# A change to a kernel

A Trainium2 kernel in raw Bass. Each change is traced through the code before it is run; then its result is given, and at the end why.

## The inputs

From the reference program:

~~~python
D_MODEL = 1024
BATCH = 1
SEQ = 256
DEPTH = 1
CHUNK = 64
N_PREV_CHUNKS = 8
HEAD_DIM = 64
N_HEADS_A = 8
REL_CLIP = 128
N_HEADS_B = 8
N_KV_B = 2
N_IDX_HEADS = 8
IDX_DIM = 64
TOPK_MAX = 256
Q_BLOCK = 128
ROPE_THETA = 500000.0
ROT_DIM = HEAD_DIM // 4
D_FF = 2816
EPS = 1e-6
WIDTH_A = N_HEADS_A * HEAD_DIM
WIDTH_B = N_HEADS_B * HEAD_DIM
WIDTH_KV_B = N_KV_B * HEAD_DIM
SPLIT_SIZES = (WIDTH_A, WIDTH_A, WIDTH_A,
               WIDTH_B, WIDTH_KV_B, WIDTH_KV_B,
               N_IDX_HEADS * IDX_DIM, IDX_DIM,
               N_IDX_HEADS,
               D_MODEL, D_MODEL)
D_IN = sum(SPLIT_SIZES)
DEPTH_2 = 4
N_MIXERS = 3
SB_HEADS = 16
SB_HEAD_DIM = D_MODEL // SB_HEADS
SB_Q_BLOCK = 128
CONV_WIDTH = 3
GLA_HEADS = 4
GLA_DK = D_MODEL // 2
GLA_DV = D_MODEL
GLA_DK_HEAD = GLA_DK // GLA_HEADS
GLA_DV_HEAD = GLA_DV // GLA_HEADS
GLA_GATE_RANK = 16
GLA_GATE_NORMALIZER = 16.0
GLA_CHUNK = 64
D_FF_2 = 4 * D_MODEL
RMS_EPS = 1e-6
_drawn_inputs = setup_inputs
def setup_inputs(seed=0):
    out = dict(first_inputs(seed))
    for name, value in second_inputs(seed + 1).items():
        if name != "x":
            out[name + "_2"] = value
    return out
def setup_inputs(seed=0):
    import zlib
    import numpy as np
    out = dict(_drawn_inputs(seed))
    spreads = {}
    factors = {'n3_g': 3.928, 'gla_b_gate_2': 3.127, 'gla_head_norm_2': 6.81}
    for name, (base, spread) in spreads.items():
        noise = np.random.default_rng([zlib.crc32(name.encode()), seed]).standard_normal(out[name].shape)
        drawn = base * np.exp(spread * noise) if base else spread * noise
        out[name] = __import__('jax').numpy.asarray(drawn.astype(out[name].dtype))
    for name, factor in factors.items():
        out[name] = (out[name] * factor).astype(out[name].dtype)
    return out
~~~

## The kernel

This version passes the check below. Parts that the changes do not touch are left out, as marked.

~~~python
from contextlib import ExitStack
import numpy as np
import concourse.bass as bass
from concourse import mybir
F32 = mybir.dt.float32
F32R = mybir.dt.float32r
I32 = mybir.dt.int32
SIGN = -2 ** 31
ALU = mybir.AluOpType
ACT = mybir.ActivationFunctionType
AX_X = mybir.AxisListType.X
P = 128
SEQ = 256
NT = SEQ // P
D = 1024
KT = D // P
BANK = 512
PANELS = 4
PART = PANELS * BANK
EPS = 1e-6
# ... lines 21 to 47 left out
def stage_list():
    st = []
    def add(kind, **kw):
# ... lines 51 to 68 left out
    for s in st:
        s.update({"n_" + k: v for k, v in run.items()})
        kind = s["kind"]
        if kind in QK_BANKS:
# ... lines 73 to 93 left out
        if kind in ("branch", "mix_gla"):
            run["y"] += 1
        if kind in ("mix_sb", "mix_conv"):
            run["xt"] += 1
        if kind in ("out", "gated", "squared"):
            run["acc"] += 1
        if kind in ("out", "branch"):
# ... lines 101 to 111 left out
        elif kind in ("gated", "squared"):
            iters, downs = (FF1_ITERS, 1) if kind == "gated" else (FF2_ITERS, 2)
# ... lines 114 to 121 left out
    for before, s in zip(st, st[1:]):
# ... lines 123 to 141 left out
    at, places = s["n_part"], {}
# ... lines 143 to 157 left out
        kind, n = s["kind"], s["n_part"]
        if kind in ("gated", "squared"):
# ... lines 160 to 218 left out
def build(nc, x_in, x_turned, w_parts, gains, first_in, const_in, suffix_in, bias_line, conv_w, gla_low, gla_up, gla_b, out):
    STAGES, TOTAL = stage_list()
    with ExitStack() as ctx:
        def sb(name, shape, dt=F32):
            return ctx.enter_context(nc.sbuf_tensor(name, shape, dt))
        def sem(name):
            return ctx.enter_context(nc.semaphore(name))
# ... lines 226 to 235 left out
        gain = sb("gain", [P, D])
# ... lines 237 to 243 left out
        stat = sb("stat", [P, 10, 6])
        gstat = sb("gstat", [P, 8, 8])
# ... lines 246 to 249 left out
        ps = ctx.enter_context(nc.psum_tensor("ps", [P, 8, BANK], F32))
        ident, gcol = first[:, 0:P], first[:, P:P + TOTAL["column"] * KT]
        Y = arena[:, 0:2048].rearrange("p (t d) -> p t d", t=NT)
        R = arena[:, 2048:3072].rearrange("p (t f) -> p t f", t=NT)
        H = [arena[:, 3072:4096].rearrange("p (t f) -> p t f", t=NT), arena[:, 0:1024].rearrange("p (t f) -> p t f", t=NT)]
        JUNK = [arena[:, 2048:3072], arena[:, 3072:4096]]
        SUM_NORM, FINAL_NORM, ROW_NORM = 0, 2, 4
        RS, NEG_RS = 7, 8
        EG = arena[:, 4096:4608].rearrange("p (t f) -> p t f", t=NT)
        BIAS = arena[:, 4608:6656].rearrange("p (h k) -> p h k", h=8)
# ... lines 260 to 311 left out
        def acc_tile(t):
            return ps[:, 2 * t:2 * t + 2, :].rearrange("p b n -> p (b n)")
# ... lines 314 to 321 left out
        gain_in = sem("gain_in")
        first_in_sem = sem("first_in")
        gcol_in = sem("gcol_in")
# ... lines 325 to 330 stand in the diff
        low_gained = sem("low_gained")
        norm_ready = sem("norm_ready")
        bank0_squared = sem("bank0_squared")
        sum_ready = sem("sum_ready")
        offset_ready = sem("offset_ready")
        var_ready = sem("var_ready")
        root_ready = sem("root_ready")
# ... lines 338 to 343 left out
        acc_ready = sem("acc_ready")
# ... lines 345 to 364 left out
        dve_step = sem("dve_step")
# ... lines 366 to 426 left out
        state_ready = sem("state_ready")
        go_ready = sem("go_ready")
        swish_ready = sem("swish_ready")
# ... lines 430 to 435 stand in the diff
            return SMALL if mix["kind"] == "mix_ab" and BANK * j == C_SMALL else BANK
        def lin_bank(j, t):
            return 4 + 2 * (j % 2) + t
# ... lines 439 to 447 left out
        def swish_half(t, half):
            return (proj[:, t, half * BANK:(half + 1) * BANK],
                    proj[:, t, 2 * D + half * BANK:2 * D + (half + 1) * BANK])
        FREED = parts_freed(STAGES)
        COLUMNS = part_columns(STAGES, PARTS)
# ... lines 453 to 458 left out
        def wait_freed(eng, n):
            name, count = FREED[n]
            eng.wait_ge({"w_used": w_used, "job_done": job_done, "acc_ready": acc_ready, "br_ready": br_ready,
                         "br_tile": br_tile}[name], count)
        def acc_bank(s, t, c):
            return 2 * NT * (s["n_acc"] - 1) + 2 * t + c + 1
# ... lines 465 to 481 left out
        class Steps:
            def __init__(self, eng, s):
                self.eng, self.s, self.n = eng, s, 0
            def mark(self, ins):
                self.n += 1
                ins.then_inc(self.s, 1)
# ... lines 488 to 494 left out
        def _(sp):
            def load_part(n):
                if n >= LOS:
                    wait_freed(sp, n - LOS)
                if n == 0:
                    sp.dma_start(X_TURNED[:, 0:2, :], x_turned[:, 0:2, :]).then_inc(x_turned_in[0], 16)
                    for kk in range(2):
                        cols = slice(kk * BANK, (kk + 1) * BANK)
                        sp.dma_start(raw[0][:, cols], w_parts[0, :, cols]).then_inc(panel_in[kk], 16)
                    sp.dma_start(X_TURNED[:, 2:4, :], x_turned[:, 2:4, :]).then_inc(x_turned_in[1], 16)
                    sp.dma_start(raw[0][:, PART // 2:PART], w_parts[0, :, PART // 2:PART]).then_inc(raw_in[0], 16)
                    sp.dma_start(X_TURNED[:, 4:KT, :], x_turned[:, 4:KT, :]).then_inc(x_turned_in[2], 16)
                    return
                if n in (1, 2):
                    sp.dma_start(raw[n][:, 0:PART // 2], w_parts[n, :, 0:PART // 2]).then_inc(half_in[n - 1], 16)
                    sp.dma_start(raw[n][:, PART // 2:PART], w_parts[n, :, PART // 2:PART]).then_inc(raw_in[n], 16)
# ... lines 511 to 513 left out
            def load_gain(q):
                if q >= 1:
                    sp.wait_ge(gain_used, q)
                sp.dma_start(gain[:], gains[q:q + 1, :].to_broadcast([P, D])).then_inc(gain_in, 16)
            def load_x(t):
                sp.dma_start(x[:, t, :], x_in[t * P:(t + 1) * P, :]).then_inc(x_tile_in[t], 16)
            def load_tables():
                sp.dma_start(const[:], const_in).then_inc(const_sem, 16)
                sp.dma_start(SUFFIX_STAGE, suffix_in).then_inc(suffix_in_sem, 16)
                for dst, src in ((cw[:], conv_w), (wlow[:], gla_low), (wup[:], gla_up), (bgate[:], gla_b)):
                    sp.dma_start(dst, src).then_inc(small_sem, 16)
            before = {}
            for index, s in enumerate(STAGES):
                if s["kind"] == "bound" and s["add"] == "rms" or s["kind"] == "mix_gla":
                    weighted = [b for b in STAGES[:index] if b["kind"] in ("gated", "squared", "lin")][-1]
# ... lines 529 to 534 left out
            for index, s in enumerate(STAGES):
                kind = s["kind"]
                if kind in WEIGHTED:
                    for n in range(s["n_part"], STAGES[index + 1]["n_part"]):
                        if n in before:
                            load_gain(before[n])
                        if n in (2, 3):
                            load_x(n - 2)
                        if n == 5:
                            load_tables()
# ... lines 545 to 557 stand in the diff
            split = [0, 0]
            nc.scalar.add_instruction(mybir.InstLoadActFuncSet(
                name=nc.get_next_instruction_name(), act_func_set_id=EXP_LN_SET, engine=mybir.EngineType.Activation))
            act.dma_start(gcol, first_in[:, P:P + TOTAL["column"] * KT]).then_inc(gcol_in, 16)
            act.dma_start(ident, first_in[:, 0:P]).then_inc(first_in_sem, 16)
            def split_hi(n, kk):
# ... lines 564 to 567 left out
                if COLUMNS[n] is None:
                    nc.scalar.activation(whi[n % HIS][:], raw[n % LOS][:], ACT.Copy).then_inc(hi_ready, 1)
                else:
# ... lines 571 to 576 left out
                    cols = slice(kk * BANK, (kk + 1) * BANK)
                    nc.scalar.activation(whi[n % HIS][:, cols], raw[n % LOS][:, cols], ACT.Copy,
                                         scale=gcol[:, COLUMNS[n] + kk:COLUMNS[n] + kk + 1]).then_inc(hi_ready, 1)
            def hi_to(end, panels=0):
                while split[0] < PARTS and (split[0], split[1]) < (end, panels):
                    split_hi(split[0], split[1])
                    split[1] += 1
                    if COLUMNS[split[0]] is None or split[1] == PANELS:
                        split[0], split[1] = split[0] + 1, 0
            def root(st, c0, c1, var):
                act.wait_ge(var_ready, var + 1)
                step(nc.scalar.activation(st[:, 2, c0:c1], st[:, 1, c0:c1], ACT.Ln))
                nc.scalar.activation(st[:, 3, c0:c1], st[:, 2, c0:c1], ACT.Exp, scale=-0.5).then_inc(root_ready, 1)
            def ffn(s, gated):
                iters, kt, it0 = s["iters"], 2 * s["downs"], NT * s["n_it"]
                act0 = s["n_gt"] if gated else s["n_sq"]
                place = ffn_parts(s)
                def hidden_hi(i, t):
                    act.wait_ge(ht_ready, it0 + NT * i + t + 1)
                    nc.scalar.activation(hhi[:, t, hidden_slots(s, i), :], ps[:, hidden_bank(s, i, t), 0:kt * P].rearrange("p (k n) -> p k n", k=kt),
                                         ACT.Copy).then_inc(hhi_ready, 1)
                def activate(i, t, between=None):
# ... lines 599 to 603 left out
                    if gated:
                        nc.scalar.activation(EG[:, t, :], ps[:, bank, 0:FF1_STEP], ACT.Exp,
                                             scale=stat[:, NEG_RS, ROW_NORM + t:ROW_NORM + t + 1]).then_inc(gexp_ready, 1)
# ... lines 607 to 609 left out
                        nc.scalar.activation(EG[:, t, :], EG[:, t, :], ACT.Ln, bias=1.0).then_inc(glog_ready, 1)
# ... lines 611 to 613 left out
                        nc.scalar.activation(EG[:, t, :], EG[:, t, :], ACT.Exp, scale=-1.0).then_inc(sig_ready, 1)
                    else:
                        nc.scalar.activation(R[:, t, :], ps[:, bank, :], ACT.Relu,
                                             scale=stat[:, RS, ROW_NORM + t:ROW_NORM + t + 1]).then_inc(relu_ready, 1)
# ... lines 618 to 620 left out
                def turned_copy(i, u):
# ... lines 622 to 624 left out
                    nc.scalar.activation(LOWER[u], turned_banks(u, 1), ACT.Copy).then_inc(tcopy_ready, 1)
                def turned_hidden_hi(i, u):
                    act.wait_ge(tsq_ready, turned_count(s, i, u))
                    wait_freed(act, place["down", i - 2][-1])
                    nc.scalar.activation(HHI_T[:, turned_slots(i, u), :, :], turned_h(i, u), ACT.Copy).then_inc(thi_ready, 1)
                first = s["n_part"]
                kind_turned = s["kind"] in TURNED_KINDS
                if s["by_panel"]:
# ... lines 633 to 640 left out
                    nc.scalar.activation(suffix[:], SUFFIX_STAGE, ACT.Copy).then_inc(suffix_ready, 1)
# ... lines 642 to 648 left out
                if kind_turned:
                    act.wait_ge(row_ps, s["n_rows"] + 1)
                    nc.scalar.activation(ROW, ps[:, 3, 0:SEQ], ACT.Copy).then_inc(row_ready, 1)
                if kind_turned and not gated:
                    for i in range(2, iters):
                        after = place["down", i - 2][-1] + 1
                        if i == 2:
                            for j, t in ((0, 0), (0, 1), (1, 0)):
                                hidden_hi(j, t)
                            hi_to(after + 1)
                            hidden_hi(1, 1)
                        else:
                            hi_to(after + 1)
# ... lines 662 to 665 left out
                        hi_to(after + 4)
                    for u in range(2):
                        turned_hidden_hi(iters - 1, u)
                if kind_turned:
                    return
                for i in range(2, iters):
                    after = place["down", i - 2][-1] + 1
                    hi_to(after + (0 if gated and i == 2 else 2 if gated else 1))
                    activate(i, 0, lambda t: hidden_hi(0 if i == 2 else i - 1, t))
                    hi_to(after + (3 if gated else 2))
                    activate(i, 1)
# ... lines 677 to 685 stand in the diff
                tight = s["woven_kind"] in ("mix_ab", "mix_sb", "mix_gla")
                def evac(j, t):
                    act.wait_ge(norm_ready, s["norms"])
                    act.wait_ge(job_done, s["n_job"] + nth_job(j, t))
                    bank = lin_bank(2 if tight and j > 2 else j, t)
                    if job_width(mix, j) == SMALL:
                        pieces = ((C_KB, 0, 192), (C_KI + 64, 128, 64), (C_VB, 192, 136))
                    else:
                        pieces = ((j * BANK, 0, BANK),)
                    for column, at, width in pieces:
                        ins = nc.scalar.activation(proj[:, t, column:column + width], ps[:, bank, at:at + width], ACT.Copy,
                                                   scale=stat[:, RS, ROW_NORM + t:ROW_NORM + t + 1])
                    ins.then_inc(lin_evac if t == NT - 1 else lin_first, 1)
                if mix["kind"] == "mix_gla":
                    act.wait_ge(low_gained, 1)
                    nc.scalar.activation(WLOW_HI, WLOW_RAW, ACT.Copy).then_inc(wlow_hi_ready, 1)
                    nc.scalar.activation(WUP, wup[:], ACT.Copy).then_inc(wup_hi_ready, 1)
# ... lines 703 to 709 left out
            def turned_hi(s, t, half):
                b = 2 * t + half
                act.wait_ge(tr_ready, 4 * s["xt_tr"] + b + 1)
                nc.scalar.activation(xhi[:, 4 * half:4 * half + 4, t * P:(t + 1) * P],
                                     ps[:, b, :].rearrange("p (k n) -> p k n", k=4), ACT.Copy).then_inc(xhi_ready, 1)
            def squares(t, col):
                return nc.scalar.activation(JUNK[t], x[:, t, :], ACT.Square, scale=D ** -0.5, accum_out=stat[:, 0, col:col + 1])
            def first_bound(s, part):
                for b in range(KT // 2):
                    if b < 3:
                        act.wait_ge(x_turned_in[b], 16)
                    nc.scalar.activation(xhi[:, 2 * b:2 * b + 2, :], X_TURNED[:, 2 * b:2 * b + 2, :], ACT.Copy).then_inc(xhi_ready, 1)
# ... lines 722 to 724 left out
                for t in range(NT):
                    act.wait_ge(x_tile_in[t], 16)
                    ins = squares(t, ROW_NORM + t)
# ... lines 728 to 738 stand in the diff
                        nc.scalar.activation(JUNK[t][:, 0:BANK], ps[:, 2 * t, :], ACT.Square, scale=D ** -0.5,
                                             accum_out=stat[:, 0, c]).then_inc(bank0_squared, 1)
                        act.wait_ge(acc_ready, acc_bank(s, t, 1))
                        nc.scalar.activation(JUNK[t][:, BANK:D], ps[:, 2 * t + 1, :], ACT.Square, scale=D ** -0.5,
                                             accum_out=stat[:, 9, c]).then_inc(sum_ready, 1)
                        act.wait_ge(sum_ready, s["n_chain"] + t + 1)
                        act.wait_ge(offset_ready, NT * s["n_rms"] + t + 1)
                        step(nc.scalar.activation(stat[:, 2, c], stat[:, 9, c], ACT.Ln, bias=stat[:, 6, c]))
                        nc.scalar.activation(stat[:, 3, c], stat[:, 2, c], ACT.Exp, scale=-0.5).then_inc(root_ready, 1)
                    if s["final"]:
                        act.wait_ge(x_half, x_updates(s, t) - 2)
                        squares(t, FINAL_NORM + t).then_inc(sum_ready, 1)
                        root(stat, FINAL_NORM + t, FINAL_NORM + t + 1, s["n_var"] + t)
                    if s["turn"]:
                        hi_to(part + (4 if t == 1 else 3 if s["final"] else 2))
                        for half in range(2):
                            turned_hi(s, t, half)
                        ins = squares(t, ROW_NORM + t)
                        if t == NT - 1:
                            ins.then_inc(sum_ready, 1)
# ... lines 759 to 761 left out
            def copy_t(base, b, scale=1.0, dst=None):
                act.wait_ge(qk_tr, base + b + 1)
                d = dst if dst is not None else arena[:, b * BANK:(b + 1) * BANK]
                return nc.scalar.activation(d, ps[:, b % 4, :], ACT.Copy, scale=scale).then_inc(qk_act, 1)
            def ab_copy(b):
                act.wait_ge(qk_tr, b + 1)
                nc.scalar.activation(arena[:, b * BANK:(b + 1) * BANK], ps[:, AB_BANKS[b], :], ACT.Copy).then_inc(qk_act, 1)
            def ab_relu(p):
# ... lines 770 to 774 left out
                nc.scalar.activation(REL[p % 2], ps[:, b:b + 2, 0:SPAN], ACT.Relu, scale=0.125).then_inc(ix_relu, 1)
            def ab_exp(e):
                act.wait_ge(nmax_ready, e + 1)
                for r in range(2):
                    for t, (a, b) in enumerate(((256, 384), (0, 256))):
                        c = 2 * t + r
                        ins = nc.scalar.activation(PAIR[e % 4][:, r, a:b], PAIR[e % 4][:, r, a:b], ACT.Exp, scale=-1.0,
                                                   bias=unit_stat[:, 0, e % 4, c:c + 1],
                                                   accum_out=unit_stat[:, 1, e % 4, c:c + 1])
                ins.then_inc(p_exp, 1)
            def ab_turned(e):
                act.wait_ge(ptr_ready, e + 1)
                nc.scalar.activation(PAIR[e % 4], ps[:, 2:4, 0:SPAN], ACT.Copy).then_inc(pt_ready, 1)
            def ab_o_hi(e):
                act.wait_ge(pv_ready, e + 1)
                nc.scalar.activation(OHI[:, e, :], ps[:, 6 + e % 2, 0:SEQ], ACT.Copy).then_inc(o_hi_ready, 1)
            def ab_gate(s, step_of, of_b, t):
# ... lines 792 to 797 left out
                else:
                    nc.scalar.activation(g, g, ACT.Exp, scale=-1.0).then_inc(gate_b_ready if of_b else gate_a_ready, 1)
# ... lines 800 to 910 left out
            def sb_o_hi(s, b):
                act.wait_ge(sbpv_ready, 8 * s["n_sb"] + 2 * b + 2)
                nc.scalar.activation(xhi[:, 2 * b:2 * b + 2, :], ps[:, mixed_bank(b), :].rearrange("p (k n) -> p k n", k=2),
                                     ACT.Copy).then_inc(xhi_ready, 1)
# ... lines 915 to 963 left out
            def conv_copy(s, b):
                act.wait_ge(qk_tr, s["n_qk"] + b + 1)
                nc.scalar.activation(HT[:, 2 * b:2 * b + 2, 2:258], ps[:, b, :].rearrange("p (k n) -> p k n", k=2),
                                     ACT.Copy).then_inc(qk_act, 1)
            def conv_tap(s, pair):
# ... lines 969 to 972 left out
                for k in (2 * pair, 2 * pair + 1):
                    nc.scalar.activation(AC[:, k, :], HT[:, k, 0:256], ACT.Copy, scale=cw[:, k, 0:1]).then_inc(tap0_ready, 1)
            def conv_hi(b):
                act.wait_ge(conv_ready, b + 1)
                nc.scalar.activation(xhi[:, 2 * b:2 * b + 2, :], AC[:, 2 * b:2 * b + 2, :], ACT.Copy).then_inc(xhi_ready, 1)
# ... lines 978 to 1006 left out
            def gla_gates():
# ... lines 1008 to 1010 left out
                nc.scalar.activation(GL, GL, ACT.Ln, bias=1.0).then_inc(gl_ready, 1)
            def gla_decays():
# ... lines 1013 to 1015 left out
                nc.scalar.activation(Q_SLOTS[:, :, 2, :], Q_SLOTS[:, :, 2, :], ACT.Exp, scale=1.0 / 16.0).then_inc(gx_ready, 1)
                act.wait_ge(gdiff_ready, 2)
                nc.scalar.activation(GKS, GKS, ACT.Exp, scale=1.0 / 16.0).then_inc(gx_ready, 1)
                act.wait_ge(gdiff_ready, 3)
                nc.scalar.activation(GQX, GQX, ACT.Exp, scale=1.0 / 16.0).then_inc(gx_ready, 1)
            def gla_keys_copy():
                act.wait_ge(kn_ps, 1)
                act.wait_ge(qk_scaled, 1)
                nc.scalar.activation(GKN, ps[:, 0, :], ACT.Copy).then_inc(kn_sb, 1)
            def gla_swish(s, t, half):
# ... lines 1026 to 1030 left out
                nc.scalar.activation(e, e, ACT.Exp, scale=-1.0).then_inc(swish_ready, 1)
            def gla_squares(t):
                act.wait_ge(go_ready, t + 1)
                for h in range(4):
                    ins = nc.scalar.activation(SQUARES, acc_tile(t)[:, h * 256:(h + 1) * 256], ACT.Square, scale=256.0 ** -0.5,
                                               accum_out=gstat[:, 0, 4 * t + h:4 * t + h + 1])
                    if h < 3:
                        step(ins)
                ins.then_inc(sum_ready, 1)
            def gla_root(s, t):
                root(gstat, 4 * t, 4 * t + 4, s["n_var"] + t)
            def gla_lin(s, part0, evac):
                act.wait_ge(low_ready, 1)
                nc.scalar.activation(LOW_ROW, ps[0:96, 1, 0:SEQ], ACT.Copy)
                nc.scalar.activation(LOW, ps[0:96, 0, SEQ:2 * SEQ], ACT.Copy).then_inc(rms_row, 1)
                hi_to(part0 + 8, 1)
                act.wait_ge(low_scaled, 1)
                nc.scalar.activation(LOW_SPLIT, LOW, ACT.Copy).then_inc(low_hi_ready, 1)
# ... lines 1049 to 1055 left out
                gla_decays()
                hi_to(part0 + 11)
                evac(3, 0)
# ... lines 1059 to 1065 stand in the diff
                hi_to(part0 + 13)
                gla_swish(s, 0, 0)
                hi_to(part0 + 14)
                evac(4, 1)
                gla_swish(s, 1, 0)
                hi_to(part0 + 15)
                gla_squares(0)
# ... lines 1073 to 1086 stand in the diff
                kind = s["kind"]
                if kind == "bound":
                    bound(s, STAGES[index + 1]["n_part"])
                elif kind == "gated":
                    ffn(s, True)
                elif kind == "squared":
# ... lines 1093 to 1106 left out
        def _(dve):
            step = Steps(dve, dve_step)
            split = [0, 0]
            def split_lo(n, kk):
# ... lines 1111 to 1114 left out
                else:
                    cols = slice(kk * BANK, (kk + 1) * BANK)
# ... lines 1117 to 1121 left out
            def lo_to(end, panels=0):
                while split[0] < PARTS and (split[0], split[1]) < (end, panels):
                    split_lo(split[0], split[1])
                    split[1] += 1
                    if COLUMNS[split[0]] is None or split[1] == PANELS:
                        split[0], split[1] = split[0] + 1, 0
            def mean_square(st, c0, c1, chain):
                dve.wait_ge(sum_ready, chain + 1)
                nc.vector.tensor_scalar(st[:, 1, c0:c1], st[:, 0, c0:c1], EPS, None, ALU.add).then_inc(var_ready, 1)
            def newton(st, c0, c1, chain):
                dve.wait_ge(root_ready, chain + 1)
                step(nc.vector.tensor_tensor(st[:, 4, c0:c1], st[:, 3, c0:c1], st[:, 3, c0:c1], ALU.mult))
                step(nc.vector.tensor_tensor(st[:, 5, c0:c1], st[:, 4, c0:c1], st[:, 1, c0:c1], ALU.mult))
                step(nc.vector.tensor_scalar(st[:, 6, c0:c1], st[:, 5, c0:c1], -0.5, 1.5, ALU.mult, ALU.add))
                step(nc.vector.tensor_tensor(st[:, RS, c0:c1], st[:, 6, c0:c1], st[:, 3, c0:c1], ALU.mult))
            def wait_gain(q):
                dve.wait_ge(gain_in, 16 * (q + 1))
            def turned_lo_half(s, t, half):
                dve.wait_ge(xhi_ready, 4 * s["xt"] + 2 * t + half + 1)
                part = (slice(None), slice(4 * half, 4 * half + 4), slice(t * P, (t + 1) * P))
# ... lines 1142 to 1146 left out
            def first_bound(s, part):
# ... lines 1148 to 1152 left out
                lo_to(part + 3)
                c = slice(ROW_NORM, ROW_NORM + NT)
                mean_square(stat, ROW_NORM, ROW_NORM + NT, s["n_chain"])
# ... lines 1156 to 1161 stand in the diff
                    first_bound(s, part)
                    return
                def halves(update):
# ... lines 1165 to 1170 stand in the diff
                                                              in1=x[:, t, cols], op0=ALU.mult, op1=ALU.add)
                    def plus_normed_sum(cols, half):
                        return nc.vector.scalar_tensor_tensor(out=x[:, t, cols], in0=Y[:, t, cols],
                                                              scalar=stat[:, 4, SUM_NORM + t:SUM_NORM + t + 1],
                                                              in1=x[:, t, cols], op0=ALU.mult, op1=ALU.add)
                    def normed(cols, half):
                        return nc.vector.scalar_tensor_tensor(out=x[:, t, cols], in0=x[:, t, cols],
                                                              scalar=stat[:, RS, FINAL_NORM + t:FINAL_NORM + t + 1],
                                                              in1=gain[:, cols], op0=ALU.mult, op1=ALU.mult)
                    def gained(half):
                        cols = slice(half * BANK, (half + 1) * BANK)
                        return nc.vector.scalar_tensor_tensor(out=Y[:, t, cols], in0=ps[:, 2 * t + half, :], scalar=-0.5,
                                                              in1=gain[:, cols], op0=ALU.mult, op1=ALU.mult)
                    if s["add"] == "rms":
                        c = slice(SUM_NORM + t, SUM_NORM + t + 1)
                        wait_gain(q)
                        dve.wait_ge(bank0_squared, NT * s["n_rms"] + t + 1)
                        nc.vector.tensor_scalar(stat[:, 6, c], stat[:, 0, c], EPS, None, ALU.add).then_inc(offset_ready, 1)
                        step.mark(gained(0))
                        dve.wait_ge(offset_ready, NT * s["n_rms"] + t + 1)
                        dve.wait_ge(sum_ready, chain + 1)
                        if t < NT - 1:
                            step.mark(gained(1))
                        else:
                            gained(1).then_inc(gain_used, 1)
                        step(nc.vector.tensor_tensor(stat[:, 1, c], stat[:, 9, c], stat[:, 6, c], ALU.add))
                        dve.wait_ge(root_ready, chain + 1)
# ... lines 1198 to 1207 left out
                    if s["final"]:
# ... lines 1209 to 1212 left out
                        dve.wait_ge(x_half, x_updates(s, t) - 2)
# ... lines 1214 to 1221 left out
                if s["turn"]:
# ... lines 1223 to 1226 left out
                    nc.vector.tensor_scalar(stat[:, NEG_RS, c], stat[:, RS, c], -1.0, None, ALU.mult).then_inc(norm_ready, 1)
            def ffn(s, gated):
                iters, kt, it0, gt0 = s["iters"], 2 * s["downs"], NT * s["n_it"], s["n_gt"]
                place = ffn_parts(s)
                def hidden_lo(i, t):
                    dve.wait_ge(hhi_ready, it0 + NT * i + t + 1)
                    part = (slice(None), t, hidden_slots(s, i), slice(None))
                    nc.vector.tensor_tensor(hlo[part], ps[:, hidden_bank(s, i, t), 0:kt * P].rearrange("p (k n) -> p k n", k=kt),
                                            hhi[part].bitcast(F32), ALU.subtract).then_inc(hlo_ready, 1)
# ... lines 1236 to 1247 left out
                def turned_sum(i, u):
                    dve.wait_ge(tcopy_ready, turned_count(s, i, u))
                    nc.vector.tensor_tensor(LOWER[u], turned_banks(u, 0), LOWER[u], ALU.add).then_inc(tsum_ready, 1)
# ... lines 1251 to 1267 left out
                if kind_turned and not gated:
                    lo_to(first + 8)
                    for i in range(2, iters):
                        after = place["down", i - 2][-1] + 1
# ... lines 1272 to 1308 left out
                for i in range(2, iters):
                    after = place["down", i - 2][-1] + 1
                    lo_to(after + (0 if gated and i == 2 else 2 if gated else 1))
                    for t in range(NT):
                        hidden_lo(0 if i == 2 else i - 1, t)
                    gate(i, 0)
                    lo_to(after + (3 if gated else 2))
                    gate(i, 1)
# ... lines 1317 to 1325 stand in the diff
                if mix["kind"] == "mix_gla":
                    dve.wait_ge(wlow_hi_ready, 1)
                    nc.vector.tensor_tensor(WLOW_LO, WLOW_RAW, WLOW_HI.bitcast(F32), ALU.subtract).then_inc(wlow_lo_ready, 1)
                    dve.wait_ge(wup_hi_ready, 1)
# ... lines 1330 to 1333 left out
            def copy_t(base, b, scale=1.0, dst=None):
                dve.wait_ge(qk_tr, base + b + 1)
                d = dst if dst is not None else arena[:, b * BANK:(b + 1) * BANK]
                if scale == 1.0:
                    nc.vector.tensor_copy(d, ps[:, b % 4, :]).then_inc(qk_dve, 1)
                else:
                    nc.vector.tensor_scalar(d, ps[:, b % 4, :], scale, None, ALU.mult).then_inc(qk_dve, 1)
# ... lines 1341 to 1380 left out
            def ab_biased(e):
# ... lines 1382 to 1386 left out
                if e < 4:
                    bias = BIAS[:, 2 * e:2 * e + 2, :]
                    nc.vector.scalar_tensor_tensor(out=PAIR[e % 4][:, :, 0:256], in0=ps[:, 0:2, 0:256], scalar=-0.125,
                                                   in1=bias[:, :, 255::-1], op0=ALU.mult, op1=ALU.subtract)
                    nc.vector.scalar_tensor_tensor(out=PAIR[e % 4][:, :, 256:384], in0=ps[:, 0:2, 256:384], scalar=-0.125,
                                                   in1=bias[:, :, 127::-1], op0=ALU.mult, op1=ALU.subtract).then_inc(biased, 1)
# ... lines 1393 to 1418 left out
            def branch_sum(t, half):
                step.wait()
                cols = slice(half * BANK, (half + 1) * BANK)
# ... lines 1422 to 1638 left out
            def gla_decays():
# ... lines 1640 to 1643 left out
                nc.vector.tensor_tensor(Q_SLOTS[:, :, 2, :], CHUNKS[:, :, 3, :], last[:, :, 2, :].to_broadcast([P, 4, 64]),
                                        ALU.add).then_inc(gdiff_ready, 1)
# ... lines 1646 to 1649 left out
                nc.vector.tensor_tensor(K_SLOTS[:, :, 1, :], K_SLOTS[:, :, 0, :], last[:, :, 1, :].to_broadcast([P, 4, 64]),
                                        ALU.add).then_inc(gdiff_ready, 1)
# ... lines 1652 to 1671 left out
            def gla_normed(t, half):
                for h in (2 * half, 2 * half + 1):
                    ins = nc.vector.scalar_tensor_tensor(
                        out=Y[:, t, h * 256:(h + 1) * 256], in0=acc_tile(t)[:, h * 256:(h + 1) * 256],
                        scalar=gstat[:, RS, 4 * t + h:4 * t + h + 1], in1=gain[:, h * 256:(h + 1) * 256],
                        op0=ALU.mult, op1=ALU.mult)
                    if (t, h) != (NT - 1, 3):
                        step.mark(ins)
                if (t, half) == (NT - 1, 1):
                    ins.then_inc(gain_used, 1)
            def gla_swished(s, t, half):
                if (t, half) == (NT - 1, 1):
                    dve.wait_ge(gain_used, s["n_gain"] + 1)
                else:
                    step.wait()
                dve.wait_ge(swish_done, (1, 3, 2, 4)[2 * t + half])
                cols = slice(half * BANK, (half + 1) * BANK)
                nc.vector.tensor_tensor(Y[:, t, cols], Y[:, t, cols], swish_half(t, half)[0], ALU.mult).then_inc(y_ready, 1)
# ... lines 1690 to 1725 left out
            def mix_gla(s, part0):
                turn = s["then"]
                lo_to(part0 + 3)
                wait_gain(s["n_gain"])
                gla_norm(s, 0)
                gla_normed(0, 0)
                gla_swished(s, 0, 0)
# ... lines 1733 to 1747 stand in the diff
                kind = s["kind"]
                if kind == "bound":
                    bound(s, STAGES[index + 1]["n_part"])
                elif kind == "gated":
                    ffn(s, True)
                elif kind == "squared":
# ... lines 1754 to 1767 left out
        def _(pool):
# ... lines 1769 to 1774 left out
            def squared(s):
# ... lines 1776 to 1787 left out
            def mix_ab(s):
                for t in range(NT):
# ... lines 1790 to 1796 left out
                    nc.gpsimd.tensor_tensor(v[:, :, 0:16], ROPE_A, ROPE_B, ALU.add).then_inc(rope_done, 1)
# ... lines 1798 to 1811 left out
            def mix_gla(s):
# ... lines 1813 to 1825 left out
                for i, (t, half) in enumerate(((0, 0), (1, 0), (0, 1), (1, 1))):
                    pool.wait_ge(swish_ready, i + 1)
                    e, g = swish_half(t, half)
# ... lines 1829 to 1835 stand in the diff
                elif kind == "mix_sb":
                    mix_sb(s)
                elif kind == "mix_conv":
                    for half in range(2):
                        cols = slice(half * BANK, (half + 1) * BANK)
                        for t in range(NT):
                            pool.wait_ge(lin_evac if t == NT - 1 else lin_first, s["n_lin"] - 3 + half)
                            nc.gpsimd.tensor_tensor(proj[:, t, cols], proj[:, t, cols], proj[:, t, D + half * BANK:D + (half + 1) * BANK],
# ... lines 1844 to 1847 left out
        def _(pe):
# ... lines 1849 to 1913 left out
            def ffn(s, gated):
                iters, downs, it0 = s["iters"], s["downs"], NT * s["n_it"]
# ... lines 1916 to 1971 left out
                def down_block(i, j, kk, t, c, first):
# ... lines 1973 to 1976 left out
                    if last:
                        ins.then_inc(acc_ready, 1)
# ... lines 1979 to 2448 left out
            def conv_out(s, mix):
                n0, nxt = s["n_part"], s["turn_next"]
                def rows(t, c, ks):
                    for k in ks:
# ... lines 2453 to 2464 left out
                        if k == KT - 1:
                            ins.then_inc(acc_ready, 1)
# ... lines 2467 to 2528 left out
            def gla_update(s):
                pe.wait_ge(kn_sb, 1)
                pe.wait_ge(qk_act, s["n_qka"] + 2)
                pe.wait_ge(qk_dve, s["n_qkd"] + 2)
                pe.wait_ge(lin_first, s["n_lin"] - 2)
                for h in range(4):
                    ins = nc.tensor.matmul(ps[:, 2 + h // 2, (h % 2) * 256:(h % 2 + 1) * 256], GKN[:, h * P:(h + 1) * P],
                                           proj[:, 0, D + h * 256:D + (h + 1) * 256], start=True, stop=True)
                ins.then_inc(upd_ready, 1)
# ... lines 2538 to 2547 left out
            def gla_from_state():
                for h in range(4):
                    ins = nc.tensor.matmul(acc_tile(1)[:, h * 256:(h + 1) * 256], GQI[:, h * 256 + 64:h * 256 + 192],
                                           STATE[:, h * 256:(h + 1) * 256], start=False, stop=(h % 2 == 1))
                ins.then_inc(go_ready, 1)
            def gla_between(s, j, t, k):
# ... lines 2554 to 2561 left out
                elif at == (2, 1, 7):
                    gla_turn(s, 2)
                    gla_turn(s, 3)
                elif at == (4, 0, 7):
# ... lines 2566 to 2578 stand in the diff
                    gla_within(s, 0)
                elif at == (5, 0, 5):
# ... lines 2581 to 2587 stand in the diff
                def rows(t, c, ks):
                    for k in ks:
                        n = n0 + 2 * c + k // 4
                        if t == 0 and k % 4 == 0:
# ... lines 2592 to 2603 left out
                        if k == KT - 1:
                            ins.then_inc(acc_ready, 1)
# ... lines 2606 to 2647 left out
        both = np.concatenate([gate.reshape(D, FF1_ITERS, 1, FF1_STEP), up.reshape(D, FF1_ITERS, 1, FF1_STEP)], 2)
# ... lines 2649 to 2697 left out
~~~

## The check

Each version is built for the chip and then run in the instruction-level simulator with its race detector on. The run must end, and the outputs must be finite and agree with the reference within bounds. A version can fail by a data race, a semaphore race, a deadlock, NaN or inf, wrong values, a read of memory that it has not written, or a refusal by the build. The simulator fills memory that was never written with NaN and refuses most reads of bytes that still belong to an earlier tile.

## Change 1, to the kernel above

~~~diff
--- before.py
+++ after.py
@@ -325,6 +325,9 @@
         x_turned_in = [sem("x_turned_in0"), sem("x_turned_in1"), sem("x_turned_in2")]
         panel_in = [sem("panel_in0"), sem("panel_in1")]
         warm_ready = sem("warm_ready")
+        scale_ready = sem("scale_ready")
+        last_scaled = sem("last_scaled")
+        last_summed = sem("last_summed")
         half_in = [sem("half_in1"), sem("half_in2")]
         gain_used = sem("gain_used")
         x_half = sem("x_half")
@@ -430,6 +433,8 @@
         swish_done = sem("swish_done")
         out_done = sem("out_done")
         GAINS, PARTS = TOTAL["gain"], TOTAL["part"]
+        RIGHT = slice(768, D)
+        LAST_PIECES = (slice(0, 384), slice(384, 768))
         def up_bank(i, t):
             return (6 if i == 1 else 4) + t
         def job_width(mix, j):
@@ -545,13 +550,13 @@
                         load_part(n)
                 elif kind == "store":
                     sp.wait_ge(x_half, s["n_x"] - s["last_updates"] * (NT - 1))
-                    for t in range(NT):
-                        for half in range(2):
-                            cols = slice(half * BANK, (half + 1) * BANK)
-                            if t == NT - 1:
-                                sp.wait_ge(x_half, s["n_x"] - 1 + half)
-                            sp.dma_start(out[t * P:(t + 1) * P, cols], x[:, t, cols]).then_inc(out_done, 16)
-                    sp.wait_ge(out_done, 32 * NT)
+                    for half in range(2):
+                        cols = slice(half * BANK, (half + 1) * BANK)
+                        sp.dma_start(out[0:P, cols], x[:, 0, cols]).then_inc(out_done, 16)
+                    for half, cols in enumerate(LAST_PIECES):
+                        sp.wait_ge(x_half, s["n_x"] - 1 + half)
+                        sp.dma_start(out[P:2 * P, cols], x[:, 1, cols]).then_inc(out_done, 16)
+                    sp.wait_ge(out_done, 32 * NT + 16)
         @block.scalar
         def _(act):
             step = Steps(act, act_step)
@@ -677,9 +682,12 @@
                     if i == 2:
                         for t in range(NT):
                             hidden_hi(1, t)
-                    hi_to(after + 4)
-                for t in range(NT):
-                    hidden_hi(iters - 1, t)
+                    if i < iters - 1:
+                        hi_to(after + 4)
+                hi_to(after + 3, 1)
+                hidden_hi(iters - 1, 0)
+                hi_to(after + 4)
+                hidden_hi(iters - 1, 1)
             def lin(s):
                 jobs, part0 = 2 * s["doubles"], s["n_part"]
                 mix = s["woven"]
@@ -728,11 +736,30 @@
                     hi_to(part + 3, t)
                 ins.then_inc(sum_ready, 1)
                 root(stat, ROW_NORM, ROW_NORM + NT, s["n_var"])
+            def last_tile(s):
+                t, c = NT - 1, slice(SUM_NORM + NT - 1, SUM_NORM + NT)
+                act.wait_ge(acc_ready, acc_bank(s, t, 0))
+                nc.scalar.activation(JUNK[t][:, 0:BANK], ps[:, 2 * t, :], ACT.Square, scale=D ** -0.5,
+                                     accum_out=stat[:, 0, c]).then_inc(bank0_squared, 1)
+                act.wait_ge(acc_ready, acc_bank(s, t, 1))
+                nc.scalar.activation(JUNK[t][:, BANK:D], ps[:, 2 * t + 1, :], ACT.Square, scale=D ** -0.5,
+                                     accum_out=stat[:, 9, c]).then_inc(sum_ready, 1)
+                act.wait_ge(sum_ready, s["n_chain"] + t + 1)
+                act.wait_ge(offset_ready, NT * s["n_rms"] + t + 1)
+                step(nc.scalar.activation(stat[:, 2, c], stat[:, 9, c], ACT.Ln, bias=stat[:, 6, c]))
+                nc.scalar.activation(stat[:, 3, c], stat[:, 2, c], ACT.Exp, scale=-0.5).then_inc(root_ready, 1)
+                act.wait_ge(scale_ready, 1)
+                nc.scalar.activation(Y[:, t, RIGHT], Y[:, t, RIGHT], ACT.Copy, scale=stat[:, 4, c]).then_inc(last_scaled, 1)
+                act.wait_ge(last_summed, 1)
+                act.dma_start(out[t * P:(t + 1) * P, RIGHT], x[:, t, RIGHT]).then_inc(out_done, 16)
             def bound(s, part):
                 if s["add"] is None:
                     first_bound(s, part)
                     return
                 for t in range(NT):
+                    if s["then"]["kind"] == "store" and t == NT - 1:
+                        last_tile(s)
+                        continue
                     if s["add"] == "rms":
                         c = slice(SUM_NORM + t, SUM_NORM + t + 1)
                         act.wait_ge(acc_ready, acc_bank(s, t, 0))
@@ -1059,7 +1086,8 @@
                 for a in range(4):
                     act.wait_ge(gdiff_ready, 4 + a)
                     nc.scalar.activation(GK[a], GK[a], ACT.Exp, scale=1.0 / 16.0).then_inc(gx_ready, 1)
-                evac(3, 1)
+                    if a == 1:
+                        evac(3, 1)
                 hi_to(part0 + 12)
                 evac(4, 0)
                 gla_keys_copy()
@@ -1073,14 +1101,14 @@
                 gla_root(s, 0)
                 evac(5, 0)
                 gla_swish(s, 0, 1)
+                turned_hi(s["then"], 0, 0)
                 gla_squares(1)
-                turned_hi(s["then"], 0, 0)
                 evac(5, 1)
             def mix_gla(s, part0):
+                gla_root(s, 1)
                 turned_hi(s["then"], 0, 1)
                 hi_to(part0 + 4)
                 gla_swish(s, 1, 1)
-                gla_root(s, 1)
                 for half in range(2):
                     turned_hi(s["then"], 1, half)
             for index, s in enumerate(STAGES):
@@ -1156,6 +1184,27 @@
                 lo_to(part + 3, 1)
                 newton(stat, ROW_NORM, ROW_NORM + NT, s["n_chain"])
                 nc.vector.tensor_scalar(stat[:, NEG_RS, c], stat[:, RS, c], -1.0, None, ALU.mult).then_inc(norm_ready, 1)
+            def last_tile(s, chain):
+                t, c = NT - 1, slice(SUM_NORM + NT - 1, SUM_NORM + NT)
+                def gained(cols):
+                    step.mark(nc.vector.scalar_tensor_tensor(out=Y[:, t, cols], in0=acc_tile(t)[:, cols], scalar=-0.5,
+                                                             in1=gain[:, cols], op0=ALU.mult, op1=ALU.mult))
+                dve.wait_ge(bank0_squared, NT * s["n_rms"] + t + 1)
+                nc.vector.tensor_scalar(stat[:, 6, c], stat[:, 0, c], EPS, None, ALU.add).then_inc(offset_ready, 1)
+                gained(slice(0, BANK))
+                dve.wait_ge(offset_ready, NT * s["n_rms"] + t + 1)
+                dve.wait_ge(sum_ready, chain + 1)
+                gained(slice(BANK, D))
+                step(nc.vector.tensor_tensor(stat[:, 1, c], stat[:, 9, c], stat[:, 6, c], ALU.add))
+                dve.wait_ge(root_ready, chain + 1)
+                step(nc.vector.scalar_tensor_tensor(out=stat[:, 5, c], in0=stat[:, 3, c], scalar=stat[:, 1, c],
+                                                    in1=stat[:, 3, c], op0=ALU.mult, op1=ALU.mult))
+                nc.vector.scalar_tensor_tensor(out=stat[:, 4, c], in0=stat[:, 5, c], scalar=-3.0,
+                                               in1=stat[:, 3, c], op0=ALU.add, op1=ALU.mult).then_inc(scale_ready, 1)
+                dve.wait_ge(scale_ready, 1)
+                for cols in LAST_PIECES:
+                    nc.vector.scalar_tensor_tensor(out=x[:, t, cols], in0=Y[:, t, cols], scalar=stat[:, 4, c],
+                                                   in1=x[:, t, cols], op0=ALU.mult, op1=ALU.add).then_inc(x_half, 1)
             def bound(s, part):
                 chain, q = s["n_chain"], s["n_gain"]
                 if s["add"] is None:
@@ -1165,6 +1214,9 @@
                     for half in range(2):
                         update(slice(half * BANK, (half + 1) * BANK), half).then_inc(x_half, 1)
                 for t in range(NT):
+                    if s["then"]["kind"] == "store" and t == NT - 1:
+                        last_tile(s, chain)
+                        continue
                     def plus_scaled_sum(cols, half):
                         dve.wait_ge(acc_ready, acc_bank(s, t, half))
                         return nc.vector.scalar_tensor_tensor(out=x[:, t, cols], in0=acc_tile(t)[:, cols], scalar=s["add"],
@@ -1317,9 +1369,12 @@
                     if i == 2:
                         for t in range(NT):
                             hidden_lo(1, t)
-                    lo_to(after + 4)
-                for t in range(NT):
-                    hidden_lo(iters - 1, t)
+                    if i < iters - 1:
+                        lo_to(after + 4)
+                lo_to(after + 3, 1)
+                hidden_lo(iters - 1, 0)
+                lo_to(after + 4)
+                hidden_lo(iters - 1, 1)
             def lin(s):
                 jobs, part0 = 2 * s["doubles"], s["n_part"]
                 mix = s["woven"]
@@ -1733,15 +1788,14 @@
                 gla_normed(0, 1)
                 turned_lo_half(turn, 0, 0)
                 gla_swished(s, 0, 1)
-                dve.wait_ge(sum_ready, s["n_chain"] + 2)
                 mean_square(gstat, 4, 8, s["n_chain"] + 1)
+                newton(gstat, 4, 8, s["n_chain"] + 1)
                 turned_lo_half(turn, 0, 1)
+                gla_normed(1, 0)
                 lo_to(part0 + 4)
-                newton(gstat, 4, 8, s["n_chain"] + 1)
-                for half in range(2):
-                    gla_normed(1, half)
-                for half in range(2):
-                    gla_swished(s, 1, half)
+                gla_swished(s, 1, 0)
+                gla_normed(1, 1)
+                gla_swished(s, 1, 1)
                 for half in range(2):
                     turned_lo_half(turn, 1, half)
             for index, s in enumerate(STAGES):
@@ -1829,7 +1883,11 @@
                     nc.gpsimd.tensor_tensor(e, e, g, ALU.mult).then_inc(swish_done, 1)
             for s in STAGES:
                 kind = s["kind"]
-                if kind == "squared":
+                if kind == "store":
+                    pool.wait_ge(last_scaled, 1)
+                    nc.gpsimd.tensor_tensor(x[:, NT - 1, RIGHT], Y[:, NT - 1, RIGHT], x[:, NT - 1, RIGHT], ALU.add
+                                            ).then_inc(last_summed, 1)
+                elif kind == "squared":
                     squared(s)
                 elif kind == "mix_ab":
                     mix_ab(s)
@@ -2566,13 +2624,13 @@
                     gla_cross()
                 elif at == (4, 1, 0):
                     gla_keys_turn(s)
-                elif at == (4, 1, 3):
+                elif at == (4, 1, 4):
                     gla_diagonal(0)
-                elif at == (4, 1, 4):
+                elif at == (4, 1, 5):
                     gla_diagonal(1)
-                elif at == (4, 1, 5):
+                    gla_update(s)
+                elif at == (4, 1, 6):
                     gla_diagonal(2)
-                    gla_update(s)
                 elif at == (4, 1, 7):
                     gla_diagonal(3)
                 elif at == (5, 0, 3):
@@ -2581,7 +2639,7 @@
                     gla_within(s, 1)
                 elif at == (5, 0, 7):
                     gla_from_state()
-                elif at == (5, 1, 5):
+                elif at == (5, 1, 2):
                     turn_half(s["then"], 0, 0)
             def gla_out(s, mix):
                 n0, nxt, turn = s["n_part"], s["turn_next"], mix["then"]
~~~

### Trace

1. The hunks in order.
- Three semaphores are added: `scale_ready`, `last_scaled`, `last_summed`.
- `RIGHT` is columns 768:1024, and `LAST_PIECES` is 0:384 and 384:768.
- The SP store has two DMAs for tile 0 and two for tile 1, with a final wait of `32 * NT + 16`.
- In the ACT ffn tail, `hidden_hi(iters - 1, 0)` goes between two split calls.
- ACT gets `last_tile`: squares, root, an in-place scaling of `Y[:, 1, RIGHT]`, and a DMA.
- In ACT GLA, `evac(3, 1)` is earlier, `turned_hi(..., 0, 0)` precedes `gla_squares(1)`, and `gla_root(s, 1)` opens `mix_gla`.
- DVE gets `last_tile` and the matching ffn tail. Its `mix_gla` is reordered and loses one `sum_ready` wait.
- Pool adds `Y` to `x` in `RIGHT`.
- PE moves the diagonals, the update, and `turn_half` from (5,1,5) to (5,1,2).

2. Do the stores cover the output, and do the counts agree? Tile 0 columns 0:512 and 512:1024 follow `x_half >= n_x - last_updates`. With two updates by the last tile, that is `n_x - 2`. Tile 1 stores 0:384 at `n_x - 1` and 384:768 at `n_x`. DVE raises `x_half` once per piece, hence twice, as before. ACT stores 768:1024. `out_done` receives 5 × 16 = 80, and `32 * 2 + 16` = 80. The Trainium skill's DMA page says only the full increment means the data landed. This wait is the total of all increments, so no subset of them can satisfy it.

3. Does every `last_tile` scalar exist before its read? ACT writes `stat[:, 0, c]` and raises `bank0_squared`, then DVE writes `stat[:, 6, c]` and raises `offset_ready`. ACT waits for that and for `sum_ready`, then takes Ln of column 9 with bias 6. The Ln is wrapped in `step`, and Exp raises `root_ready`. DVE waits on `offset_ready` and `sum_ready` before writing `stat[:, 1, c]`, which is also stepped. `stat[:, 5, c]` is stepped, and `stat[:, 4, c]` raises `scale_ready`, which DVE itself awaits. The skill's warning that DRAIN does not protect a same-engine scalar read is met by these waits.

4. Is the arithmetic right? `Y` is -0.5·g·y. Column 5 is r·v·r, and column 4 is (v·r² - 3)·r. The product is g·y·r·(1.5 - 0.5·v·r²), which is one Newton step. For v·r² = 1 the factor is exactly g·y·r. Both signs agree.

5. Is `gain` loaded for tile 1? The new function has no `wait_gain`, but tile 0 of the same bound runs the printed rms branch with `wait_gain(q)` for the same q on the same engine. The missing `gain_used` increment could only matter to a later wait on it, such as that of a later gain load. The store follows this bound, and no weighted stage comes after it.

6. Is the split over three engines ordered? DVE writes `Y[:, 1, 512:1024]` with a mark, and the following `step` waits on every mark before `scale_ready`. ACT then rewrites only 768:1024, while DVE reads and writes only 0:768. Pool waits for `last_scaled`, reads `Y` and `x` in `RIGHT`, and raises `last_summed` before the ACT DMA. The last older write of that part of `x` is DVE's, well before `scale_ready`. `JUNK[1]` is arena 3072:4096 and `Y` is 0:2048, so they are disjoint. Pool touches only SBUF.

7. Is there a PSUM bank conflict in the last tile? `gained(slice(0, BANK))` reads bank 2 after `bank0_squared`, while ACT may read bank 3. `gained(slice(BANK, D))` reads bank 3 after `sum_ready`. Each bank has one reader at a time.

8. Can the ffn tails block? Formerly both last hiddens followed `hi_to(after + 4)`. Now one comes after (`after + 3`, 1), a smaller requirement. `hi_to` compares `(3, 0) < (3, 1)`, so it takes one panel, or a whole part without columns. DVE stops at the same point. At middle trips i < iters - 1 the old call remains.

9. Does the removed `dve.wait_ge(sum_ready, s["n_chain"] + 2)` matter? `mean_square(..., s["n_chain"] + 1)` waits for `chain + 1`, the same number.

10. Does moving the root make a cycle? ACT's `gla_root(s, 1)` needs DVE's mean square. That sits behind `turned_lo_half(turn, 0, 0)` and `gla_swished(s, 0, 1)`, fed by `turned_hi` (0,0) and swish (0,1), which ACT issued in `gla_lin`. DVE's `newton` then needs only that root. `turned_lo_half(turn, 0, 1)` comes after it and needs the next ACT instruction. No cycle appears.

11. Is `gla_swished(s, 1, 1)` still covered for h = 2? The earlier `step.wait()` in swished (1,0) no longer comes after `gla_normed(1, 1)`. The remaining wait is `gain_used`, raised by h = 3, the next DVE instruction after h = 2. The skill's PSUM page calls the VectorE queue strict FIFO, and its semaphore page material puts engine increments at completion. The base kernel has the same form in `ab_biased`, where only the second of two writes signals. The wait for h = 3 thus covers h = 2, and marks stay counted.

12. `turn_half` at (5,1,2) asks whether `y_ready` can depend on a later k of that job. It needs DVE `lo_to` of mix parts 0..2, that is lin parts 12..14, and ACT `hi_to(part0 + 15)`. Part 14 needs the slot of part 14 - HIS. With HIS = 4 that is part 10, whose use ends at (5,1,3), a deadlock. With HIS = 5 it is part 9, finished at (4,1,7). The definition is left out.

13. Step 12 can be tested by the placement of splits. `hi_to(part0 + 15)` stands before `gla_squares(0)` and `evac(5, 0)`. In gated ffn `hi_to(after + 2)` precedes `activate(i, 0)`; four slots would hold it for tile 1 of the same up job, while five need only the previous down part. The printed schedule suits five or more, but this remains an inference.

14. Does the early turn overwrite live data? It writes bank 0, whose readers, squares (0) and normed (0,0), precede `y_ready`. `turned_hi` writes `xhi[:, 0:4, 0:128]`, and job (5,1) uses tile 1 columns 128:256. Job (5,0) is already behind in PE order.

15. `evac(3, 1)` between GK 1 and 2 needs job (3,1). The printed betweens place nothing in job 3, and `gla_cross` is at (4,0,7). Jobs after 2 share banks 4 and 5, so the earlier evacuation frees bank 5 sooner. The update still follows `kn_sb`, at the same (4,1,5). The diagonals keep their mutual order, though their bodies and banks are left out.

16. The stage fields `s["then"]` and the last bound being rms rest on left-out lines; nothing printed contradicts them. The riskiest new access is the three-engine `RIGHT` strip, closed by `scale_ready`, `last_scaled` and `last_summed`. The remaining doubt is the (5,1,2) turn over weight slots. The forecast is a pass.

Verdict before the run: it passes the check (chance of passing: 82 in 100).

### Result

The version passed the check. It also gave the right result on a Trainium2 chip.

## Why change 1 passed

A near version failed with a data race:

~~~text
PsumBankConflict: PSUM bank conflict (core 0): Activation READ(ps) and the earlier DVE READ(ps) both use PSUM bank 2, partitions 0-31, and nothing orders them: the earlier instruction is DVE instruction #1655 and engine Activation is only synchronized with DVE instructions through #1647.
[cut]
~~~

From that version to this one (the hunks that bear on the fault; 7 others are left out):

~~~diff
--- before.py
+++ after.py
@@ -1186,12 +1190,10 @@
                     step.mark(nc.vector.scalar_tensor_tensor(out=Y[:, t, cols], in0=acc_tile(t)[:, cols], scalar=-0.5,
                                                              in1=gain[:, cols], op0=ALU.mult, op1=ALU.mult))
-                dve.wait_ge(acc_ready, acc_bank(s, t, 0))
-                gained(slice(0, BANK))
                 dve.wait_ge(bank0_squared, NT * s["n_rms"] + t + 1)
                 nc.vector.tensor_scalar(stat[:, 6, c], stat[:, 0, c], EPS, None, ALU.add).then_inc(offset_ready, 1)
-                dve.wait_ge(acc_ready, acc_bank(s, t, 1))
-                gained(slice(BANK, D))
+                gained(slice(0, BANK))
                 dve.wait_ge(offset_ready, NT * s["n_rms"] + t + 1)
                 dve.wait_ge(sum_ready, chain + 1)
+                gained(slice(BANK, D))
                 step(nc.vector.tensor_tensor(stat[:, 1, c], stat[:, 9, c], stat[:, 6, c], ALU.add))
                 dve.wait_ge(root_ready, chain + 1)
~~~

The easiest place to break is DVE's new `last_tile`, where ACT and DVE both read the accumulators of tile 1. `acc_tile(1)` covers banks 2 and 3. ACT squares `ps[:, 2 * t, :]`, which is bank 2, and raises `bank0_squared`. DVE passes `dve.wait_ge(bank0_squared, NT * s["n_rms"] + t + 1)` before `gained(slice(0, BANK))`. Bank 3 is covered the same way: `gained(slice(BANK, D))` follows `dve.wait_ge(sum_ready, chain + 1)`.

In the near version the wait directly before each `gained` call was for `acc_ready`. The second call also stood behind the `bank0_squared` wait, which covers only ACT's Square of bank 2. Each read was thus ordered behind PE and left unordered with ACT's Square of the same bank. The message reports ACT and DVE reads of bank 2, partitions 0-31, with DVE instruction #1655 unordered and ACT synchronized only through #1647. It does not name the source lines; the likely pair is `gained(slice(0, BANK))` and ACT's first Square. Bank 3 had the same gap, though no message reports it.

The deciding rule is on the Trainium skill's PSUM page and in the message: two engines may not use one bank and quadrant at once, and two reads are included. The skill measured such reads returning mostly wrong data on trn2. The near version on a chip is not run; this version's result there was right.

The `RIGHT` strip holds by `scale_ready`, `last_scaled` and `last_summed`.

The trace in hindsight. The forecast was right. Step 7 decided it: bank 2 is read by DVE after `bank0_squared`, bank 3 after `sum_ready`, which is the order the near version lacked. Steps 12 and 13 rested on `HIS`, whose value is left out, and on an inference from the schedule; the pass shows that the turn at (5,1,2) does not deadlock, without giving the slot count. Step 15 rested on unprinted diagonal bodies, step 16 on unprinted stage fields, and step 2 on `last_updates` being two. Step 6's statement about the last older write of `x` also lacks a printed line; the race detector found nothing there. The store count in step 2, 5 × 16 = 80 against `32 * 2 + 16`, recounts correctly.

To carry over. When a PSUM consumer is rewritten so that two engines read one accumulator, check that each bank's second reader waits for the first reader's completion, since a wait on the matmul alone leaves the two reads unordered.
